# A change to a kernel

A Trainium2 kernel in raw Bass. Each change is traced through the code before it is run; then its result is given, and at the end why.

## The inputs

From the reference program:

~~~python
D_MODEL = 2048
BATCH = 1
SEQ = 256
DEPTH = 2
EPS = 1e-5
ROPE_THETA = 500000.0
BLOCK = 128
NEG_INF = -1e30
SWA_WINDOW = 128
A_Q_HEADS = 16
A_KV_HEADS = 4
A_HEAD_DIM = 64
A_Q_COLS = A_Q_HEADS * A_HEAD_DIM
A_KV_COLS = A_KV_HEADS * A_HEAD_DIM
B_WIDTH = 1024
CONV_WIDTH = 3
IN0_SPLITS = [A_Q_COLS, A_Q_COLS + A_KV_COLS, A_Q_COLS + 2 * A_KV_COLS,
              A_Q_COLS + 2 * A_KV_COLS + B_WIDTH, A_Q_COLS + 2 * A_KV_COLS + 2 * B_WIDTH]
IN0_COLS = A_Q_COLS + 2 * A_KV_COLS + 3 * B_WIDTH
MIX0_WIDTH = A_Q_COLS + B_WIDTH
C_Q_RANK = 512
C_HEADS = 16
C_HEAD_DIM = 128
IDX_HEADS = 16
IDX_HEAD_DIM = 64
INDEX_TOPK = 256
IN1_SPLITS = [C_Q_RANK, C_Q_RANK + C_HEAD_DIM, C_Q_RANK + 2 * C_HEAD_DIM,
              C_Q_RANK + 2 * C_HEAD_DIM + IDX_HEAD_DIM]
IN1_COLS = C_Q_RANK + 2 * C_HEAD_DIM + IDX_HEAD_DIM + IDX_HEADS
UQ_COLS = C_HEADS * C_HEAD_DIM + IDX_HEADS * IDX_HEAD_DIM
MIX1_WIDTH = C_HEADS * C_HEAD_DIM
PEER_HEADS = 8
PEER_N_KEYS = 128
def setup_inputs(seed: int = 0) -> dict:
    key = jax.random.key(seed)
    ks = jax.random.split(key, 24)
    f32 = jnp.float32
    def nrm(k, shape, scale):
        return jax.random.normal(k, shape, f32) * scale
    def gain(k, n):
        return 1.0 + 0.02 * jax.random.normal(k, (n,), f32)
    return {
        'x': jax.random.normal(ks[0], (BATCH, SEQ, D_MODEL), f32),
        'positions': jnp.broadcast_to(jnp.arange(SEQ, dtype=jnp.int32), (BATCH, SEQ)),
        'norm_mix0': gain(ks[1], D_MODEL),
        'w_in0': nrm(ks[2], (D_MODEL, IN0_COLS), D_MODEL ** -0.5),
        'sinks0': nrm(ks[3], (A_Q_HEADS,), 0.5),
        'conv_w0': nrm(ks[4], (CONV_WIDTH, B_WIDTH), CONV_WIDTH ** -0.5),
        'w_out0': nrm(ks[5], (MIX0_WIDTH, D_MODEL), MIX0_WIDTH ** -0.5),
        'norm_ffn0': gain(ks[6], D_MODEL),
        'peer_wq0': nrm(ks[7], (D_MODEL, PEER_HEADS * PEER_QDIM), D_MODEL ** -0.5),
        'peer_keys0': nrm(ks[8], (PEER_HEADS, 2, PEER_N_KEYS, PEER_HALF), PEER_HALF ** -0.5),
        'peer_u0': nrm(ks[9], (PEER_EXPERTS, D_MODEL), D_MODEL ** -0.5),
        'peer_v0': nrm(ks[10], (PEER_EXPERTS, D_MODEL), 0.25),
        'norm_mix1': gain(ks[11], D_MODEL),
        'w_in1': nrm(ks[12], (D_MODEL, IN1_COLS), D_MODEL ** -0.5),
        'g_qa1': gain(ks[13], C_Q_RANK),
        'w_uq1': nrm(ks[14], (C_Q_RANK, UQ_COLS), C_Q_RANK ** -0.5),
        'w_out1': nrm(ks[15], (MIX1_WIDTH, D_MODEL), MIX1_WIDTH ** -0.5),
        'norm_ffn1': gain(ks[16], D_MODEL),
        'peer_wq1': nrm(ks[17], (D_MODEL, PEER_HEADS * PEER_QDIM), D_MODEL ** -0.5),
        'peer_keys1': nrm(ks[18], (PEER_HEADS, 2, PEER_N_KEYS, PEER_HALF), PEER_HALF ** -0.5),
        'peer_u1': nrm(ks[19], (PEER_EXPERTS, D_MODEL), D_MODEL ** -0.5),
        'peer_v1': nrm(ks[20], (PEER_EXPERTS, D_MODEL), 0.25),
        'norm_final': gain(ks[21], D_MODEL),
    }
def setup_inputs(seed=0):
    import zlib
    import numpy as np
    out = dict(_drawn_inputs(seed))
    spreads = {}
    factors = {'sinks0': 3.546, 'g_qa1': 2.877, 'norm_ffn1': 3.737, 'norm_final': 2.76}
    for name, (base, spread) in spreads.items():
        noise = np.random.default_rng([zlib.crc32(name.encode()), seed]).standard_normal(out[name].shape)
        drawn = base * np.exp(spread * noise) if base else spread * noise
        out[name] = __import__('jax').numpy.asarray(drawn.astype(out[name].dtype))
    for name, factor in factors.items():
        out[name] = (out[name] * factor).astype(out[name].dtype)
    return out
~~~

## The kernel

This version passes the check below. Parts that the changes do not touch are left out, as marked.

~~~python
from contextlib import ExitStack
import numpy as np
import concourse.bass as bass
from concourse import mybir
P = 128
D = 2048
T = 256
NB = T // P
KT_ = D // P
CH = 512
EPS = 1e-5
NEG = -1e30
TAKEN = -3e38
ROPE_THETA = 500000.0
HALF_ROT = 16
CONV_COLS = 1024
Q_RANK = 512
IN1_COLS = 848
TOPK_KEYS = 64
HEADS = 16
PEER_H = 8
PEER_K = 16
NKEY = 128
SLOTS = PEER_H * PEER_K
RING = 8
WSLOTS = 4
TRANSPOSES = [("h0", 0, 8), ("qk0", 0, 6), ("keys0", 0, 4), ("h1", 0, 4), ("h1", 1, 4)] + [
    (name, b, n) for b in (0, 1) for name, n in (("h2", 4), ("cq", 1), ("qk1", 7), ("keys1", 4), ("h3", 4))]
LARGE = [("in0_qkv", 0, 6, 3), ("in0_conv", 0, 12, 0), ("out0", 0, 8, 4)]
SMALL = [("wq0", 0, 16, 4), ("out0", 1, 16, 4), ("wq0", 1, 16, 4)] + [
    (name, b, tiles, chunks) for b in (0, 1)
    for name, tiles, chunks in (("in1", 8, 2), ("uq", 6, 6), ("out1", 16, 4), ("wq1", 16, 4))]
CONV_ORDER = (2, 3, 4, 5, 0, 1)
HALVES = 2 * len(CONV_ORDER)
CONV_BESIDE = [(2, 3), (4, 5), (6,), (7,), (8,), (9,), (10,), (11,)]
NORMS = [(0, (0, 1)), (1, (0,)), (1, (1,)), (2, (0,)), (3, (0,)), (2, (1,)), (3, (1,)),
         (4, (0,)), (4, (1,))]
HEAD_OF_PLACE = [(0, 2, 1, 3), (0, 1, 2, 3)]
def ahead(table, name, b):
    return table[:[row[:2] for row in table].index((name, b))]
def tr_before(name, b=0):
    return sum(row[2] for row in ahead(TRANSPOSES, name, b))
def tiles_before(name, b=0):
    return sum(row[2] for row in ahead(LARGE if (name, b) in [r[:2] for r in LARGE] else SMALL, name, b))
def chunk_before(name, b=0):
    return sum(row[3] for row in ahead(LARGE + SMALL, name, b))
def copied_before(name, b=0):
    return sum(row[3] for row in ahead(LARGE + SMALL, name, b) if not row[0].startswith("out"))
def added_before(name, b=0):
    return 2 + sum(row[3] for row in ahead(LARGE + SMALL, name, b) if row[0].startswith("out"))
def gains_loaded(n):
    return 1 + sum(NORMS[i][0] != NORMS[i - 1][0] for i in range(1, n + 1))
def norm_before(n):
    return sum(len(blocks) for _, blocks in NORMS[:n])
def program(nc, x, positions, norm_mix0, w_in0, sinks0, conv_w0, w_out0, norm_ffn0, peer_wq0,
            peer_keys0, peer_u0, peer_v0, norm_mix1, w_in1, g_qa1, w_uq1, w_out1, norm_ffn1,
            peer_wq1, peer_keys1, peer_u1, peer_v1, norm_final, out):
    fp32 = mybir.dt.float32
    bf16 = mybir.dt.bfloat16
    u32 = mybir.dt.uint32
    i32 = mybir.dt.int32
    ALU = mybir.AluOpType
    ACT = mybir.ActivationFunctionType
    AX = mybir.AxisListType
    ctx = ExitStack()
    with ctx:
        def sb(name, shape, dt=fp32):
            return ctx.enter_context(nc.sbuf_tensor(name, shape, dt))
        def sem(name):
            return ctx.enter_context(nc.semaphore(name))
        X = sb("X", [P, NB, D])
        H = sb("H", [P, NB, D])
        HT = sb("HT", [P, KT_, T])
        MT = sb("MT", [P, KT_, T])
        PR = sb("PR", [P, 9216])
        A = sb("A", [P, 4096])
        ring = sb("ring", [P, RING, D])
# ... lines 78 to 80 left out
        KT = sb("KT", [P, 1024])
        ident = sb("ident", [P, P])
        band = sb("band", [P, T])
        keep = sb("keep", [P, T])
        VB = sb("VB", [P, NB, P])
# ... lines 86 to 102 left out
        gate = sb("gate", [P, NB, SLOTS])
# ... lines 104 to 106 left out
        wgt = sb("wgt", [P, SLOTS])
        ps = ctx.enter_context(nc.psum_tensor("ps", [P, 8 * 512], fp32))
        def flat(t):
            return t[:, :, :].rearrange("p a b -> p (a b)")
        Hf, MTf = flat(H), flat(MT)
        QKV = PR[:, 0:3072].rearrange("p (b n) -> p b n", b=NB)
        GATES = PR[:, 3072:9216].rearrange("p (g t) -> p g t", t=T)
        PKT0 = PR[:, 4096:6144].rearrange("p (g n) -> p g n", n=NKEY)
        PKN0 = Hf[:, 2048:4096].rearrange("p (g n) -> p g n", n=NKEY)
        C1, UQ = PR[:, 0:IN1_COLS], PR[:, IN1_COLS:IN1_COLS + 3072]
        PQT = PR[:, 0:2048].rearrange("p (g t) -> p g t", t=P)
        PKT1 = PR[:, 2048:4096].rearrange("p (g n) -> p g n", n=NKEY)
        IQT = PR[:, 8192:9216].rearrange("p (g t) -> p g t", t=P)
# ... lines 120 to 123 left out
        MTB = MTf.rearrange("p (b k t) -> p b k t", b=NB, t=P)
# ... lines 125 to 128 left out
        SC = [[A[:, 0:1024], A[:, 1024:2048]], [A[:, 0:1024]] * 2]
        PT = [[A[:, 2048:3072], A[:, 3072:4096]], [A[:, 1024:2048]] * 2]
        SC, PT = ([[t.rearrange("p (h k) -> p h k", h=4) for t in pair] for pair in both] for both in (SC, PT))
        IXL = A[:, 0:1024].rearrange("p (h k) -> p h k", h=4)
        ixsum = A[:, 1024:1024 + T]
        junk = kdup[:, :].bitcast(bf16)
        def inA(at, groups, n):
            return A[:, at:at + groups * n].rearrange("p (g n) -> p g n", n=n)
        top_s, top_i = inA(0, 2 * PEER_H, PEER_K), inA(256, 2 * PEER_H, PEER_K).bitcast(u32)
        best_s, best_j = inA(512, PEER_H, PEER_K), inA(640, PEER_H, PEER_K).bitcast(u32)
        gelu = A[:, 1280:1280 + SLOTS]
        half_j, half_i = inA(768, 2, SLOTS).bitcast(u32), inA(1024, 2, SLOTS)
        wring = ring[:, :, :].rearrange("p (s two) n -> p s (two n)", two=2)
        def wtile(slot):
            return wring[:, slot, :].rearrange("p (k n) -> p k n", n=CH)
        def small(t):
            return t.rearrange("p (k n) -> p k n", n=CH)
        tiles_l0 = [small(t) for t in (PR[:, 2048:4096], PR[:, 6144:8192], A[:, 2048:4096], HTf[:, 2048:4096])]
        tiles_l1 = [small(t) for t in (PR[:, 4096:6144], PR[:, 6144:8192], A[:, 2048:4096], MTf[:, 2048:4096])]
        def bank(i, n=1, w=512):
            return ps[:, i * 512:(i + n - 1) * 512 + w]
        last_h, last_x = bank(0, 4), bank(4, 4)
        x_loaded, gain_loaded, small_loaded = sem("x_loaded"), sem("gain_loaded"), sem("small_loaded")
        keys_loaded, out_stored = sem("keys_loaded"), sem("out_stored")
        w_loaded = [sem(f"w_loaded{i}") for i in range(WSLOTS)]
        w_used = sem("w_used")
        s_loaded = [sem(f"s_loaded{i}") for i in range(WSLOTS)]
        s_used = sem("s_used")
        keys1_loaded = sem("keys1_loaded")
# ... lines 158 to 174 left out
        part_read = sem("part_read")
        heads_routed = sem("heads_routed")
        landed = [sem(f"landed{i}") for i in range(RING)]
        ring_free = sem("ring_free")
        dots_saved, dots_ready, gelu_ready = sem("dots_saved"), sem("dots_ready"), sem("gelu_ready")
        lifted = sem("lifted")
        vec_step, act_step, pool_step = sem("vec_step"), sem("act_step"), sem("pool_step")
        gains = [norm_mix0, norm_ffn0, norm_mix1, norm_ffn1, norm_final]
        keys_dram = [peer_keys0, peer_keys1]
        u_dram, v_dram = [peer_u0, peer_u1], [peer_v0, peer_v1]
        def transposes(stage, b=0):
            def pack(srcs, dst):
                return [(srcs[i:i + 4], dst(i)) for i in range(0, len(srcs), 4)]
            def cols(t, n, at=0):
                return [t[:, at + k * P:at + (k + 1) * P] for k in range(n)]
            if stage == "h0":
# ... lines 191 to 214 left out
            def load_qkv_tile(n):
                sp.dma_start(wtile(n % WSLOTS), w_in0.rearrange("(h k p) n -> h p k n", h=2, p=P)
                             [n % 2][:, :, (n // 2) * CH:(n // 2 + 1) * CH]).then_inc(w_loaded[n % WSLOTS], 16)
# ... lines 218 to 228 left out
            def load_chunks(n0, w, c0, chunks):
                w = w.rearrange("(h k p) n -> h p k n", h=2, p=P)
                with sp.Fori(0, chunks // 2) as i:
                    for c in range(2):
                        for h in range(2):
                            n = n0 + 2 * c + h
                            sp.wait_ge(w_used, i * 4 + (n - WSLOTS + 1))
                            sp.dma_start(wtile(n % WSLOTS), w[h][:, :, bass.ds((i * 2 + (c0 + c)) * CH, CH)]
                                         ).then_inc(w_loaded[n % WSLOTS], 16)
            def load_gain(n):
                sp.wait_ge(h_ready, norm_before(n))
                sp.dma_start(gain[:, :], gains[NORMS[n][0]].partition_broadcast(P)).then_inc(gain_loaded, 16)
# ... lines 241 to 249 left out
            def load_quarters(name, b, w, tiles):
                w = w.rearrange("(q k p) n -> q p k n", q=4, p=P)
                n0 = tiles_before(name, b)
                with sp.Fori(0, 4) as i:
                    for q in range(4):
                        slot = (n0 + q) % WSLOTS
                        sp.wait_ge(s_used, i * 4 + (n0 + q + 1))
                        sp.dma_start(tiles[slot], w[q][:, :, bass.ds(i * CH, CH)]).then_inc(s_loaded[slot], 16)
# ... lines 258 to 290 left out
        def _(pool):
            steps = [0]
            def link(ins):
                steps[0] += 1
                ins.then_inc(pool_step, 1)
                pool.wait_ge(pool_step, steps[0])
            nc.gpsimd.iota(iota16[:, :], pattern=[[1, PEER_K]], base=0, channel_multiplier=0,
                           allow_small_or_imprecise_dtypes=True)
            nc.gpsimd.memset(ident[:, :], 0.0)
            link(nc.gpsimd.memset(band[:, :], 0.0))
            nc.gpsimd.affine_select(out=ident[:, :], in_=ident[:, :], compare_op=ALU.not_equal, fill=1.0,
                                    base=0, pattern=[[-1, P]], channel_multiplier=1)
            nc.gpsimd.affine_select(out=band[:, 0:P], in_=band[:, 0:P], compare_op=ALU.is_gt, fill=NEG,
                                    base=0, pattern=[[1, P]], channel_multiplier=-1)
            nc.gpsimd.affine_select(out=band[:, P:T], in_=band[:, P:T], compare_op=ALU.is_ge, fill=NEG,
                                    base=0, pattern=[[-1, P]], channel_multiplier=1).then_inc(consts_ready, 1)
            bg, cg, hx = (GATES[:, 8 * i:8 * i + 8, :] for i in range(3))
            tmp = Hf[:, 0:2048].rearrange("p (g t) -> p g t", t=T)
            def tap(w):
                return conv_w[:, w, :].unsqueeze(2).broadcast_to([P, 8, T])
            pool.wait_ge(small_loaded, 64)
            pool.wait_ge(half_copied, 8)
            link(nc.gpsimd.tensor_tensor(cg, cg, hx, ALU.mult))
            nc.gpsimd.tensor_tensor(hx, cg, tap(2), ALU.mult)
            link(nc.gpsimd.tensor_tensor(tmp, cg, tap(1), ALU.mult))
            link(nc.gpsimd.tensor_tensor(hx[:, :, 1:T], hx[:, :, 1:T], tmp[:, :, 0:T - 1], ALU.add))
            link(nc.gpsimd.tensor_tensor(tmp, cg, tap(0), ALU.mult))
            link(nc.gpsimd.tensor_tensor(hx[:, :, 2:T], hx[:, :, 2:T], tmp[:, :, 0:T - 2], ALU.add))
            pool.wait_ge(half_copied, HALVES)
            hx, bg = (t.rearrange("p g (b t) -> p g b t", b=NB) for t in (hx, bg))
            nc.gpsimd.tensor_tensor(MTB[:, :, 8:16, :].rearrange("p b g t -> p g b t"), hx, bg,
                                    ALU.mult).then_inc(conv_done, 1)
            pool.wait_ge(pv_done, 8)
            pool.wait_ge(conv_done, 1)
            pool.dma_start(PKN0, peer_keys0.rearrange("h c n d -> n (h c) d")).then_inc(keys_loaded, 16)
            def gather(layer, b, table, phase):
                for n in range(SLOTS):
                    if phase == 0 and n % PEER_K == 0:
                        pool.wait_ge(heads_routed, n // PEER_K + 1)
                    pool.wait_ge(ring_free, phase * SLOTS + n + 1)
                    pool.indirect_dma_start(ring[:, n % RING, :], None, table,
                                            bass.IndirectOffsetOnAxis(eidx[:, b, n:n + 1], 0)
                                            ).then_inc(landed[n % RING], 16)
            pool.wait_ge(w_used, sum(row[2] for row in LARGE))
            for layer in range(2):
                for b in range(NB):
                    if layer or b:
                        pool.wait_ge(routed, layer * NB + b + 1)
                    gather(layer, b, u_dram[layer], layer * 4 + b * 2)
                    gather(layer, b, v_dram[layer], layer * 4 + b * 2 + 1)
        @block.scalar
        def _(act):
            steps = [0]
            def link(ins):
                steps[0] += 1
                ins.then_inc(act_step, 1)
                act.wait_ge(act_step, steps[0])
            def squares(n):
                for b in NORMS[n][1]:
                    nc.scalar.activation(H[:, b, :], X[:, b, :], ACT.Square,
                                         accum_out=stat[:, 0, b:b + 1]).then_inc(sq_done, 1)
                act.wait_ge(var_ready, n + 1)
                bs = slice(NORMS[n][1][0], NORMS[n][1][-1] + 1)
                nc.scalar.activation(stat[:, 3, bs], stat[:, 2, bs], ACT.Sqrt).then_inc(root_ready, 1)
            def copy_transposes(stage, b=0):
                n0 = tr_before(stage, b)
                for n, (srcs, dst) in enumerate(transposes(stage, b)):
                    act.wait_ge(tr_done, n0 + n + 1)
                    nc.scalar.copy(dst, bank(n, w=len(srcs) * P).rearrange("p (g n) -> p g n", n=P)).then_inc(tr_copied, 1)
            def copy_queries(name, b):
                m0 = chunk_before(name, b)
                with act.Fori(0, 2) as i:
                    for c in range(2):
                        act.wait_ge(chunk_done, i * 2 + (m0 + c + 1))
                        src = bank(4 * ((m0 + c) % 2), 4).rearrange("p (g n) -> p g n", n=512)[:, :, 0:P]
                        nc.scalar.copy(PQT[:, bass.ds(i * 8 + c * 4, 4), :], src).then_inc(chunk_copied, 1)
            def exps(layer, q):
                act.wait_ge(sc_read, q + 1)
                pr, nk = q % 2, (q % 8) // 4 + 1
                s = SC[layer][pr]
                for h in range(4):
                    last = nc.scalar.activation(s[:, h, 0:nk * P], s[:, h, 0:nk * P], ACT.Exp,
                                                bias=soft[:, pr, 0, h:h + 1], accum_out=soft[:, pr, 1, h:h + 1])
                if layer == 0:
                    last = nc.scalar.activation(soft[:, pr, 3, :], soft[:, pr, 2, :], ACT.Exp)
                last.then_inc(exp_done, 1)
            def copy_out(layer, q):
                pr, b, g, nk = q % 2, (q % 8) // 4, q % 4, (q % 8) // 4 + 1
                act.wait_ge(pt_done, q + 1)
                if layer == 1 or q >= 2:
                    act.wait_ge(pv_done, q - 1 + layer)
                src = bank(2, 2).rearrange("p (h n) -> p h n", h=4)[:, :, 0:nk * P]
                nc.scalar.copy(PT[layer][pr][:, :, 0:nk * P], src).then_inc(pt_copied, 1)
                act.wait_ge(pv_done, q + 1)
                n = (2, 4)[layer]
                dst = MT1[:, 4 * g:4 * g + 4, :] if layer else MTB[:, b, 2 * g:2 * g + 2, :]
                nc.scalar.copy(dst, bank(4 + pr, w=n * P).rearrange("p (h n) -> p h n", h=n)).then_inc(pv_copied, 1)
            def gate_exp(layer, b):
                act.wait_ge(best_ready, layer * NB + b + 1)
                nc.scalar.activation(gate[:, b, :], gate[:, b, :], ACT.Exp).then_inc(gexp_done, 1)
            def gelus(layer, b):
                act.wait_ge(dots_ready, layer * NB + b + 1)
                nc.scalar.activation(gelu[:, :], dots[:, :], ACT.Gelu).then_inc(gelu_ready, 1)
            act.wait_ge(x_loaded, 32)
            squares(0)
            copy_transposes("h0")
            act.wait_ge(angles_ready, 1)
            nc.scalar.activation(sinT[:, :, :], ang[:, :, :], ACT.Sin)
            nc.scalar.activation(cosT[:, :, :], ang[:, :, :], ACT.Sin, scale=0.5).then_inc(sines_ready, 1)
            for c in range(3):
                act.wait_ge(chunk_done, c + 1)
                for b in range(NB):
                    last = nc.scalar.copy(QKV[:, b, c * CH:(c + 1) * CH], bank(4 * (c % 2) + b))
                last.then_inc(chunk_copied, 1)
            def copy_half(n):
                act.wait_ge(half_done, n + 1)
                g = 4 * CONV_ORDER[n // 2] + 2 * (n % 2)
                nc.scalar.copy(GATES[:, g:g + 2, :], bank(6 + n % 2).rearrange("p (g t) -> p g t", t=T)
                               ).then_inc(half_copied, 1)
# ... lines 410 to 419 left out
            for b in range(NB):
                act.wait_ge(chunk_added, added_before("out0", b) + 4)
                squares(1 + b)
                if b == 0:
                    copy_transposes("keys0")
                copy_transposes("h1", b)
                copy_queries("wq0", b)
                if b:
                    gelus(0, 0)
                gate_exp(0, b)
            def copy_token_chunk(m, dst, width=CH):
                act.wait_ge(chunk_done, m + 1)
                nc.scalar.copy(dst, bank(4 * (m % 2), w=width)).then_inc(chunk_copied, 1)
            for b in range(NB):
                act.wait_ge(ring_free, RING + 2 * SLOTS * (b + 1))
                squares(3 + 2 * b)
                copy_transposes("h2", b)
                m0 = chunk_before("in1", b)
                copy_token_chunk(m0, C1[:, 0:CH])
                act.wait_ge(chunk_done, m0 + 2)
                nc.scalar.copy(VB[:, b, :], bank(4 * ((m0 + 1) % 2))[:, P:2 * P])
                copy_token_chunk(m0 + 1, C1[:, CH:IN1_COLS], IN1_COLS - CH)
                act.wait_ge(chunk_copied, copied_before("uq", b))
                nc.scalar.activation(A[:, 0:CH], C1[:, 0:CH], ACT.Square,
                                     accum_out=stat[:, 0, b:b + 1]).then_inc(cq_sq, 1)
                act.wait_ge(cq_var, b + 1)
                nc.scalar.activation(stat[:, 3, b:b + 1], stat[:, 2, b:b + 1], ACT.Sqrt).then_inc(cq_root, 1)
                copy_transposes("cq", b)
# ... lines 448 to 454 left out
                gelus(b, 1 - b)
                copy_transposes("keys1", b)
                act.wait_ge(chunk_added, added_before("out1", b) + 4)
                squares(4 + 2 * b)
                copy_transposes("h3", b)
                copy_queries("wq1", b)
                gate_exp(1, b)
            act.wait_ge(routed, 4)
            for c in range(4):
                nc.scalar.copy(bank(c), H[:, 1, c * CH:(c + 1) * CH]).then_inc(lifted, 1)
            for c in range(4):
                nc.scalar.copy(bank(4 + c), X[:, 1, c * CH:(c + 1) * CH]).then_inc(lifted, 1)
            act.wait_ge(ring_free, RING + 6 * SLOTS)
            squares(7)
            gelus(1, 1)
            act.wait_ge(ring_free, RING + 8 * SLOTS)
            nc.scalar.activation(H[:, 1, :], last_x, ACT.Square, accum_out=stat[:, 0, 1:2]).then_inc(sq_done, 1)
            act.wait_ge(var_ready, 9)
            nc.scalar.activation(stat[:, 3, 1:2], stat[:, 2, 1:2], ACT.Sqrt).then_inc(root_ready, 1)
        @block.tensor
        def _(pe):
            def transpose_stage(stage, b=0):
                n0 = tr_before(stage, b)
                banks = transposes(stage, b)
                for n, (srcs, dst) in enumerate(banks):
                    for i, s in enumerate(srcs):
                        last = nc.tensor.transpose(ps[:, n * 512 + i * P:n * 512 + (i + 1) * P], s, ident[:, :])
                    last.then_inc(tr_done, 1)
                pe.wait_ge(tr_copied, n0 + len(banks))
            def chunk_ends(used, count):
                pe.wait_ge(used, count)
                pe.nop(nofuse=True).then_inc(chunk_done, 1)
            def chunk_tile(m, tile, lhs, k0, count, width=CH, tokens=None):
                for k in range(tile.shape[1]):
                    kk = k0 + k
# ... lines 490 to 499 left out
            def conv_half(n):
                n0 = tiles_before("in0_conv") + n // 2 * 2
                if n >= 2:
                    pe.wait_ge(half_copied, n - 1)
                for g in (0, 1):
                    at = (6 + n % 2) * 512 + g * T
                    for t in range(2):
                        slot = (n0 + t) % WSLOTS
                        pe.wait_ge(w_loaded[slot], 16 * ((n0 + t) // WSLOTS + 1))
                        for k in range(8):
                            c = (n % 2 * 2 + g) * P
                            last = nc.tensor.matmul(ps[:, at:at + T], wtile(slot)[:, k, c:c + P], HT[:, 8 * t + k, :],
                                                    start=(t == k == 0), stop=(t == 1 and k == 7))
                        if n % 2 and g:
                            last.then_inc(w_used, 1)
                if n % 2:
                    pe.wait_ge(w_used, n0 + 2)
                    pe.nop(nofuse=True).then_inc(half_done, 1)
                else:
                    last.then_inc(half_done, 1)
            def out0_loop():
                n0, m0, done = tiles_before("out0"), chunk_before("out0"), added_before("out0")
                with pe.Fori(0, 2) as i:
                    for c in range(2):
                        pe.wait_ge(chunk_added, i * 2 + (done + c - 1))
                        for t in range(2):
                            n = n0 + 2 * c + t
                            if t:
                                pe.wait_ge(conv_done, 1)
                            pe.wait_ge(w_loaded[n % WSLOTS], i * 16 + 16 * (n // WSLOTS + 1))
                            chunk_tile(m0 + c, wtile(n % WSLOTS), MTB[:, 0, :, :], 8 * t, KT_).then_inc(w_used, 1)
                        chunk_ends(w_used, i * 4 + (n0 + 2 * c + 2))
            def small_loop(name, b, tiles, lhs, tokens, drained, d0):
                n0, m0 = tiles_before(name, b), chunk_before(name, b)
                with pe.Fori(0, 2) as i:
                    for c in range(2):
                        pe.wait_ge(drained, i * 2 + (d0 + c - 1))
                        for t in range(4):
                            n = n0 + 4 * c + t
                            pe.wait_ge(s_loaded[n % WSLOTS], i * 32 + 16 * (n // WSLOTS + 1))
                            chunk_tile(m0 + c, tiles[n % WSLOTS], lhs, 4 * t, KT_, tokens=tokens).then_inc(s_used, 1)
                        chunk_ends(s_used, i * 8 + (WSLOTS + n0 + 4 * c + 4))
# ... lines 542 to 556 left out
            def values(layer, q):
                pr, b, g, nk = q % 2, (q % 8) // 4, q % 4, (q % 8) // 4 + 1
                pe.wait_ge(prob_ready, q + 1)
                if q >= 1:
                    pe.wait_ge(pt_copied, q)
                for i in range(4):
                    for kb in range(nk):
                        last = nc.tensor.transpose(ps[:, 1024 + i * T + kb * P:1024 + i * T + (kb + 1) * P],
                                                   SC[layer][pr][:, i, kb * P:(kb + 1) * P], ident[:, :])
                last.then_inc(pt_done, 1)
                pe.wait_ge(pt_copied, q + 1)
                if q >= 2:
                    pe.wait_ge(pv_copied, q - 1)
                for i in range(4):
                    h = 4 * g + HEAD_OF_PLACE[layer][i]
                    for kb in range(nk):
                        if layer == 0:
                            r = 64 * (h % 2)
                            c = (4 + pr) * 512 + (h % 4 // 2) * P
                            o = ps[r:r + 64, c:c + P]
                            lhs = QKV[:, kb, 1280 + g * 64:1280 + (g + 1) * 64]
                        else:
                            o = ps[:, (4 + pr) * 512 + i * P:(4 + pr) * 512 + (i + 1) * P]
                            lhs = VB[:, kb, :]
                        last = nc.tensor.matmul(o, lhs, PT[layer][pr][:, i, kb * P:(kb + 1) * P],
                                                start=(kb == 0), stop=(kb == nk - 1))
                last.then_inc(pv_done, 1)
            def attention(layer, q0, n):
                scores(layer, q0)
                for q in range(q0, q0 + n):
                    if q + 1 < q0 + n:
                        scores(layer, q + 1)
                    if layer == 0:
                        for half in CONV_BESIDE[q]:
                            conv_half(half)
                    values(layer, q)
                pe.wait_ge(pv_copied, q0 + n)
            def key_scores(keys, count):
                for g in range(2 * PEER_H):
                    last = nc.tensor.matmul(ps[:, g * NKEY:(g + 1) * NKEY], PQT[:, g, :], keys[:, g, :],
                                            start=True, stop=True)
                last.then_inc(rs_done, 1)
                pe.wait_ge(routed, count)
            def queries_and_scores():
                n, m0, c0 = tiles_before("wq0", 0), chunk_before("wq0"), copied_before("wq0")
                for c in range(4):
                    if c >= 2:
                        pe.wait_ge(part_read, c - 1)
                    for t in range(4):
                        pe.wait_ge(s_loaded[n % WSLOTS], 16 * (n // WSLOTS + 1))
                        chunk_tile(m0 + c, tiles_l0[n % WSLOTS], HT1, 4 * t, KT_, tokens=P).then_inc(s_used, 1)
                        n += 1
                    chunk_ends(s_used, WSLOTS + n)
                    pe.wait_ge(chunk_copied, c0 + c + 1)
                    for g in range(4):
                        at = 2048 * ((m0 + c) % 2) + g * NKEY
                        last = nc.tensor.matmul(ps[:, at:at + NKEY], PQT[:, 4 * c + g, :], PKT0[:, 4 * c + g, :],
                                                start=True, stop=True)
                    last.then_inc(rs_done, 1)
                pe.wait_ge(part_read, 4)
# ... lines 617 to 641 left out
            small_loop("out0", 1, tiles_l0, MTB[:, 1, :, :], None, chunk_added, added_before("out0", 1))
            pe.wait_ge(chunk_added, added_before("out0", 1) + 4)
            pe.wait_ge(h_ready, norm_before(3))
            transpose_stage("h1", 1)
            small_loop("wq0", 1, tiles_l0, HT1, P, chunk_copied, copied_before("wq0", 1))
            pe.wait_ge(chunk_copied, copied_before("wq0", 1) + 4)
            key_scores(PKT0, 2)
            for b in range(NB):
                n, m, done = tiles_before("in1", b), chunk_before("in1", b), copied_before("in1", b)
                pe.wait_ge(h_ready, norm_before(4 + 2 * b))
                transpose_stage("h2", b)
                for c, width in enumerate((CH, IN1_COLS - CH)):
                    for t in range(4):
# ... lines 655 to 687 left out
                transpose_stage("keys1", b)
                pe.wait_ge(h_ready, norm_before(5 + 2 * b))
                transpose_stage("h3", b)
                done = copied_before("wq1", b)
                small_loop("wq1", b, tiles_l1, HT1, P, chunk_copied, done)
                pe.wait_ge(chunk_copied, done + 4)
                key_scores(PKT1, 3 + b)
        @block.vector
        def _(dve):
            steps = [0]
            V = nc.vector
            def link(ins):
                steps[0] += 1
                ins.then_inc(vec_step, 1)
                dve.wait_ge(vec_step, steps[0])
            V.memset(max8[:, :], 0.0).then_inc(ring_free, RING)
            V.memset(wgt[:, :], 0.0).then_inc(chunk_added, 2)
            def inverse_root(bs, width, summed, n_sum, var, root, n):
                st = [stat[:, i, bs] for i in range(6)]
                dve.wait_ge(summed, n_sum)
                link(V.tensor_scalar(st[1], st[0], 1.0 / width, EPS, ALU.mult, ALU.add))
                V.reciprocal(st[2], st[1]).then_inc(var, 1)
                dve.wait_ge(root, n)
                link(V.tensor_tensor(st[4], st[3], st[3], ALU.mult))
                link(V.tensor_tensor(st[4], st[4], st[1], ALU.mult))
                link(V.tensor_scalar(st[4], st[4], -0.5, 1.5, ALU.mult, ALU.add))
                link(V.tensor_tensor(st[5], st[3], st[4], ALU.mult))
            def norm(n):
                blocks = NORMS[n][1]
                inverse_root(slice(blocks[0], blocks[-1] + 1), D, sq_done, norm_before(n + 1), var_ready,
                             root_ready, n + 1)
                dve.wait_ge(gain_loaded, 16 * gains_loaded(n))
                for b in blocks:
                    V.scalar_tensor_tensor(out=H[:, b, :], in0=last_x if n == 8 else X[:, b, :],
                                           scalar=stat[:, 5, b:b + 1],
                                           in1=gain[:, :], op0=ALU.mult, op1=ALU.mult).then_inc(h_ready, 1)
                dve.wait_ge(h_ready, norm_before(n + 1))
# ... lines 725 to 758 left out
            def normalise(layer, q):
                pr, nk = q % 2, (q % 8) // 4 + 1
                dve.wait_ge(exp_done, q + 1)
                den = soft[:, pr, 1, :]
                if layer == 0:
                    link(V.tensor_tensor(den, den, soft[:, pr, 3, :], ALU.add))
                link(V.reciprocal(soft[:, pr, 5, :], den))
                s = SC[layer][pr][:, :, 0:nk * P]
                V.tensor_tensor(s, s, soft[:, pr, 5, :].unsqueeze(2).broadcast_to([P, 4, nk * P]),
                                ALU.mult).then_inc(prob_ready, 1)
# ... lines 769 to 829 left out
            def gates(layer, b):
                gt = gate[:, b, :].rearrange("p (h k) -> p h k", k=PEER_K)
                dve.wait_ge(gexp_done, layer * NB + b + 1)
                link(V.reduce_sum(gsum[:, 0, :], gt, AX.X))
                link(V.reciprocal(gsum[:, 1, :], gsum[:, 0, :]))
                V.tensor_tensor(gt, gt, gsum[:, 1, :].unsqueeze(2).broadcast_to([P, PEER_H, PEER_K]),
                                ALU.mult).then_inc(routed, 1)
                dve.wait_ge(routed, layer * NB + b + 1)
            def route(layer, b):
                dve.wait_ge(rs_done, layer * NB + b + 4)
                s = ps[:, 0:2048].rearrange("p (g n) -> p g n", n=NKEY)
                rest = MTf[:, 0:2048]
                yield from experts(b, 0, PEER_H, s, rest.rearrange("p (g n) -> p g n", n=NKEY),
                                   MTf[:, 2048:4096], PR[:, 6144:8192], rest)
                yield
                gates(layer, b)
            def first_route(c):
# ... lines 847 to 857 left out
                for n in (5, 5, 3):
# ... lines 859 to 862 left out
                    yield
            def dot(b, phase, i, s, to):
                dve.wait_ge(ring_free, i * PEER_K + (phase * SLOTS + s + RING))
                dve.wait_ge(landed[s % RING], i * 32 + 16 * (phase * SLOTS // RING + s // RING + 1))
                V.tensor_tensor_reduce(out=junk, in0=ring[:, s % RING, :],
                                       in1=last_h if phase == 6 else H[:, b, :], scale=1.0, scalar=0.0,
                                       op0=ALU.mult, op1=ALU.add, accum_out=to).then_inc(ring_free, 1)
            def weigh(b, phase, i, s, weight):
                dve.wait_ge(ring_free, i * PEER_K + (phase * SLOTS + s + RING))
                dve.wait_ge(landed[s % RING], i * 32 + 16 * (phase * SLOTS // RING + s // RING + 1))
                acc = last_x if phase == 7 else X[:, b, :]
                V.scalar_tensor_tensor(out=acc, in0=ring[:, s % RING, :], scalar=weight, in1=acc,
                                       op0=ALU.mult, op1=ALU.add).then_inc(ring_free, 1)
            def expert_dots(layer, b, phase, between=None):
                o = layer * NB + b
                if between:
                    for n in range(SLOTS):
                        dot(b, phase, n // PEER_K, n % PEER_K, dots[:, n:n + 1])
                        if n % 4 == 3:
                            between(n // 4)
                else:
                    with dve.Fori(0, PEER_H) as i:
                        for s in range(PEER_K):
                            if s == 0:
                                dve.wait_ge(dots_saved, i + 1)
                                dve.nop(nofuse=True)
                            dot(b, phase, i, s, dots16[:, s:s + 1])
                        dve.wait_ge(ring_free, i * PEER_K + (phase * SLOTS + PEER_K + RING))
                        V.tensor_copy(dots[:, bass.ds(i * PEER_K, PEER_K)], dots16[:, :]).then_inc(dots_saved, 1)
                    dve.wait_ge(dots_saved, PEER_H + 1)
                dve.wait_ge(ring_free, (phase + 1) * SLOTS + RING)
                V.tensor_copy(wgt[:, 0:1], dots[:, 0:1]).then_inc(dots_ready, 1)
                dve.wait_ge(gelu_ready, o + 1)
                link(V.tensor_tensor(wgt[:, :], gelu[:, :], gate[:, b, :], ALU.mult))
            def expert_sum(b, phase, between=None):
                if between:
                    for n in range(SLOTS):
                        weigh(b, phase, n // PEER_K, n % PEER_K, wgt[:, n:n + 1])
                        if n % 4 == 3:
                            between(n // 4)
                else:
                    with dve.Fori(0, PEER_H) as i:
                        for s in range(PEER_K):
                            weigh(b, phase, i, s, wgt[:, bass.ds(i * PEER_K + s, 1)])
                dve.wait_ge(ring_free, (phase + 1) * SLOTS + RING)
            V.memset(dots16[:, :], 0.0).then_inc(dots_saved, 1)
            norm(0)
            dve.wait_ge(small_loaded, 64)
            link(V.tensor_copy(pos_f[:, :], pos_i[:, :]))
            V.tensor_copy(sinks[:, :].rearrange("p (g o e) -> p g o e", o=2, e=2),
                          sinks_in[:, :].rearrange("p (g e o) -> p g o e", o=2, e=2))
            for i in range(HALF_ROT):
# ... lines 915 to 923 left out
            for c in (c1, c2, c3):
                link(V.scalar_tensor_tensor(out=ang[:, :, :], in0=turns[:, :, :], scalar=-c, in1=ang[:, :, :],
                                            op0=ALU.mult, op1=ALU.add))
            V.tensor_scalar(ang[:, :, :], ang[:, :, :], 3.1415925, -3.1415925, ALU.min, ALU.max).then_inc(angles_ready, 1)
            dve.wait_ge(sines_ready, 1)
            link(V.tensor_tensor(cosT[:, :, :], cosT[:, :, :], cosT[:, :, :], ALU.mult))
# ... lines 930 to 954 left out
            def index_group(b, g):
                n = (b + 1) * P
                dve.wait_ge(ix_done, 4 * b + g + 1)
                src = ps[:, (g % 2) * 1024:(g % 2 + 1) * 1024].rearrange("p (h k) -> p h k", h=4)[:, :, 0:n]
                V.scalar_tensor_tensor(out=IXL[:, :, 0:n], in0=src, scalar=0.0,
                                       in1=iw[:, b, 4 * g:4 * g + 4].unsqueeze(2).broadcast_to([P, 4, n]),
                                       op0=ALU.max, op1=ALU.mult).then_inc(ix_read, 1)
                dve.wait_ge(ix_read, 4 * b + g + 1)
                link(V.reduce_sum((ixsum if g else score)[:, 0:n], IXL[:, :, 0:n].rearrange("p h k -> p k h"), AX.X))
                if g:
                    link(V.tensor_tensor(score[:, 0:n], score[:, 0:n], ixsum[:, 0:n], ALU.add))
# ... lines 966 to 974 left out
                def heads(v, dim):
                    return v.rearrange("p (b h d) -> p b h d", b=1, d=dim)
# ... lines 977 to 1007 left out
            def out_pieces(layer, b):
                m0 = chunk_before(f"out{layer}", b)
                for c in range(4):
                    dve.wait_ge(chunk_done, m0 + c + 1)
                    cols = X[:, b, c * CH:(c + 1) * CH]
                    V.tensor_tensor(cols, bank(4 * ((m0 + c) % 2)), cols, ALU.add).then_inc(chunk_added, 1)
                    yield
                dve.wait_ge(chunk_added, added_before(f"out{layer}", b) + 4)
                norm(4 + 2 * b if layer else 2)
                yield
                yield from route(layer, b)
            def block_pieces(b):
                yield from mix_pieces(b)
                yield
                yield from out_pieces(1, b)
            def paced(pieces, at, finish=True):
                def between(place):
                    if place in at:
                        next(pieces, None)
                    if finish and place == SLOTS // 4 - 1:
                        for _ in pieces:
                            pass
                return between
            MIX_AT = (0, 6, 11, 12) + tuple(range(14, 26)) + (30,)
            OUT_AT = (1, 3, 5, 6) + tuple(range(15, 21)) + (22, 23, 24, 25, 26, 28, 29)
            def first_pieces():
                for c in range(1, 4):
                    yield from first_route(c)
                yield from out_pieces(0, 1)
            pieces = first_pieces()
            expert_dots(0, 0, 0, paced(pieces, tuple(range(9)) + (12, 14, 16, 18, 19), finish=False))
            expert_sum(0, 1, paced(pieces, range(0, 26, 2)))
            for b in range(NB):
                pieces = block_pieces(b)
                expert_dots(b, 1 - b, 2 + 2 * b, paced(pieces, MIX_AT, finish=False))
                expert_sum(1 - b, 3 + 2 * b, paced(pieces, OUT_AT))
            norm(7)
            dve.wait_ge(lifted, 8)
            expert_dots(1, 1, 6)
            expert_sum(1, 7)
            norm(8)
NAMES = ["x", "positions", "norm_mix0", "w_in0", "sinks0", "conv_w0", "w_out0", "norm_ffn0", "peer_wq0",
         "peer_keys0", "peer_u0", "peer_v0", "norm_mix1", "w_in1", "g_qa1", "w_uq1", "w_out1", "norm_ffn1",
         "peer_wq1", "peer_keys1", "peer_u1", "peer_v1", "norm_final"]
def kernel(**inputs):
# ... lines 1053 to 1056 left out
    for name in NAMES:
        a = np.ascontiguousarray(inputs[name])
        arrays[f"in_{name}"] = a
        args.append(nc.dram_tensor(f"in_{name}", a.shape, mybir.dt.from_np(a.dtype), kind="ExternalInput").ap())
    args.append(nc.dram_tensor("out", (1, T, D), mybir.dt.float32, kind="ExternalOutput").ap())
# ... lines 1062 to 1065 left out
~~~

## The check

Each version is built for the chip and then run in the instruction-level simulator with its race detector on. The run must end, and the outputs must be finite and agree with the reference within bounds. A version can fail by a data race, a semaphore race, a deadlock, NaN or inf, wrong values, a read of memory that it has not written, or a refusal by the build. The simulator fills memory that was never written with NaN and refuses most reads of bytes that still belong to an earlier tile.

## Change 1, to the kernel above

~~~diff
--- before.py
+++ after.py
@@ -35,6 +35,9 @@
 CONV_BESIDE = [(2, 3), (4, 5), (6,), (7,), (8,), (9,), (10,), (11,)]
 NORMS = [(0, (0, 1)), (1, (0,)), (1, (1,)), (2, (0,)), (3, (0,)), (2, (1,)), (3, (1,)),
          (4, (0,)), (4, (1,))]
+SHARED = {1: 4, 3: 60, 5: 60}
+DVE_COLS = 1024
+DIAGS = 8
 HEAD_OF_PLACE = [(0, 2, 1, 3), (0, 1, 2, 3)]
 def ahead(table, name, b):
     return table[:[row[:2] for row in table].index((name, b))]
@@ -50,6 +53,8 @@
     return 2 + sum(row[3] for row in ahead(LARGE + SMALL, name, b) if row[0].startswith("out"))
 def gains_loaded(n):
     return 1 + sum(NORMS[i][0] != NORMS[i - 1][0] for i in range(1, n + 1))
+def shared_before(phase, n=0):
+    return sum(SLOTS - j for p, j in SHARED.items() if p < phase) + (max(n - SHARED[phase], 0) if phase in SHARED else 0)
 def norm_before(n):
     return sum(len(blocks) for _, blocks in NORMS[:n])
 def program(nc, x, positions, norm_mix0, w_in0, sinks0, conv_w0, w_out0, norm_ffn0, peer_wq0,
@@ -148,6 +153,10 @@
         def bank(i, n=1, w=512):
             return ps[:, i * 512:(i + n - 1) * 512 + w]
         last_h, last_x = bank(0, 4), bank(4, 4)
+        part = bank(4, 2)
+        diag = [t[:, at + i * P:at + (i + 1) * P] for t, at in ((KT, 512), (A, 1408)) for i in range(DIAGS // 2)]
+        def landings(phase, n):
+            return 16 * ((phase * SLOTS + n) // RING + 1)
         x_loaded, gain_loaded, small_loaded = sem("x_loaded"), sem("gain_loaded"), sem("small_loaded")
         keys_loaded, out_stored = sem("keys_loaded"), sem("out_stored")
         w_loaded = [sem(f"w_loaded{i}") for i in range(WSLOTS)]
@@ -178,6 +187,7 @@
         ring_free = sem("ring_free")
         dots_saved, dots_ready, gelu_ready = sem("dots_saved"), sem("dots_ready"), sem("gelu_ready")
         lifted = sem("lifted")
+        wgt_ready, diag_ready, pe_freed, merged = sem("wgt_ready"), sem("diag_ready"), sem("pe_freed"), sem("merged")
         vec_step, act_step, pool_step = sem("vec_step"), sem("act_step"), sem("pool_step")
         gains = [norm_mix0, norm_ffn0, norm_mix1, norm_ffn1, norm_final]
         keys_dram = [peer_keys0, peer_keys1]
@@ -328,6 +338,9 @@
                     if phase == 0 and n % PEER_K == 0:
                         pool.wait_ge(heads_routed, n // PEER_K + 1)
                     pool.wait_ge(ring_free, phase * SLOTS + n + 1)
+                    at = phase * SLOTS + n - RING
+                    if at >= 0 and shared_before(at // SLOTS, at % SLOTS + 1):
+                        pool.wait_ge(pe_freed, shared_before(at // SLOTS, at % SLOTS + 1))
                     pool.indirect_dma_start(ring[:, n % RING, :], None, table,
                                             bass.IndirectOffsetOnAxis(eidx[:, b, n:n + 1], 0)
                                             ).then_inc(landed[n % RING], 16)
@@ -391,6 +404,14 @@
             def gelus(layer, b):
                 act.wait_ge(dots_ready, layer * NB + b + 1)
                 nc.scalar.activation(gelu[:, :], dots[:, :], ACT.Gelu).then_inc(gelu_ready, 1)
+            def diagonals(phase, n0, n1):
+                act.wait_ge(wgt_ready, (phase + 1) // 2)
+                for n in range(n0, n1):
+                    k = shared_before(phase, n)
+                    if k >= DIAGS:
+                        act.wait_ge(pe_freed, k - DIAGS + 1)
+                    nc.scalar.activation(diag[k % DIAGS], ident[:, :], ACT.Identity,
+                                         scale=wgt[:, n:n + 1]).then_inc(diag_ready, 1)
             act.wait_ge(x_loaded, 32)
             squares(0)
             copy_transposes("h0")
@@ -426,12 +447,15 @@
                 copy_queries("wq0", b)
                 if b:
                     gelus(0, 0)
+                    diagonals(1, SHARED[1], 88)
                 gate_exp(0, b)
+                if b:
+                    diagonals(1, 88, SLOTS)
             def copy_token_chunk(m, dst, width=CH):
                 act.wait_ge(chunk_done, m + 1)
                 nc.scalar.copy(dst, bank(4 * (m % 2), w=width)).then_inc(chunk_copied, 1)
             for b in range(NB):
-                act.wait_ge(ring_free, RING + 2 * SLOTS * (b + 1))
+                act.wait_ge(merged, b + 1)
                 squares(3 + 2 * b)
                 copy_transposes("h2", b)
                 m0 = chunk_before("in1", b)
@@ -458,14 +482,16 @@
                 squares(4 + 2 * b)
                 copy_transposes("h3", b)
                 copy_queries("wq1", b)
+                diagonals(3 + 2 * b, SHARED[3 + 2 * b], 112)
                 gate_exp(1, b)
+                diagonals(3 + 2 * b, 112, SLOTS)
             act.wait_ge(routed, 4)
             for c in range(4):
                 nc.scalar.copy(bank(c), H[:, 1, c * CH:(c + 1) * CH]).then_inc(lifted, 1)
+            act.wait_ge(merged, 3)
+            squares(7)
             for c in range(4):
                 nc.scalar.copy(bank(4 + c), X[:, 1, c * CH:(c + 1) * CH]).then_inc(lifted, 1)
-            act.wait_ge(ring_free, RING + 6 * SLOTS)
-            squares(7)
             gelus(1, 1)
             act.wait_ge(ring_free, RING + 8 * SLOTS)
             nc.scalar.activation(H[:, 1, :], last_x, ACT.Square, accum_out=stat[:, 0, 1:2]).then_inc(sq_done, 1)
@@ -591,11 +617,23 @@
                             conv_half(half)
                     values(layer, q)
                 pe.wait_ge(pv_copied, q0 + n)
-            def key_scores(keys, count):
+            def weigh_part(phase):
+                n0 = SHARED[phase]
+                for n in range(n0, SLOTS):
+                    k = shared_before(phase, n)
+                    pe.wait_ge(diag_ready, k + 1)
+                    pe.wait_ge(landed[n % RING], landings(phase, n))
+                    for c in range(2):
+                        at = DVE_COLS + c * CH
+                        last = nc.tensor.matmul(bank(4 + c), diag[k % DIAGS], ring[:, n % RING, at:at + CH],
+                                                start=(n == n0), stop=(n == SLOTS - 1))
+                    last.then_inc(pe_freed, 1)
+            def key_scores(keys, count, phase):
                 for g in range(2 * PEER_H):
                     last = nc.tensor.matmul(ps[:, g * NKEY:(g + 1) * NKEY], PQT[:, g, :], keys[:, g, :],
                                             start=True, stop=True)
                 last.then_inc(rs_done, 1)
+                weigh_part(phase)
                 pe.wait_ge(routed, count)
             def queries_and_scores():
                 n, m0, c0 = tiles_before("wq0", 0), chunk_before("wq0"), copied_before("wq0")
@@ -645,7 +683,7 @@
             transpose_stage("h1", 1)
             small_loop("wq0", 1, tiles_l0, HT1, P, chunk_copied, copied_before("wq0", 1))
             pe.wait_ge(chunk_copied, copied_before("wq0", 1) + 4)
-            key_scores(PKT0, 2)
+            key_scores(PKT0, 2, 1)
             for b in range(NB):
                 n, m, done = tiles_before("in1", b), chunk_before("in1", b), copied_before("in1", b)
                 pe.wait_ge(h_ready, norm_before(4 + 2 * b))
@@ -691,7 +729,7 @@
                 done = copied_before("wq1", b)
                 small_loop("wq1", b, tiles_l1, HT1, P, chunk_copied, done)
                 pe.wait_ge(chunk_copied, done + 4)
-                key_scores(PKT1, 3 + b)
+                key_scores(PKT1, 3 + b, 3 + 2 * b)
         @block.vector
         def _(dve):
             steps = [0]
@@ -870,8 +908,9 @@
             def weigh(b, phase, i, s, weight):
                 dve.wait_ge(ring_free, i * PEER_K + (phase * SLOTS + s + RING))
                 dve.wait_ge(landed[s % RING], i * 32 + 16 * (phase * SLOTS // RING + s // RING + 1))
-                acc = last_x if phase == 7 else X[:, b, :]
-                V.scalar_tensor_tensor(out=acc, in0=ring[:, s % RING, :], scalar=weight, in1=acc,
+                cols = DVE_COLS if i * PEER_K + s >= SHARED.get(phase, SLOTS) else D
+                acc = last_x if phase == 7 else X[:, b, 0:cols]
+                V.scalar_tensor_tensor(out=acc, in0=ring[:, s % RING, 0:cols], scalar=weight, in1=acc,
                                        op0=ALU.mult, op1=ALU.add).then_inc(ring_free, 1)
             def expert_dots(layer, b, phase, between=None):
                 o = layer * NB + b
@@ -893,7 +932,8 @@
                 dve.wait_ge(ring_free, (phase + 1) * SLOTS + RING)
                 V.tensor_copy(wgt[:, 0:1], dots[:, 0:1]).then_inc(dots_ready, 1)
                 dve.wait_ge(gelu_ready, o + 1)
-                link(V.tensor_tensor(wgt[:, :], gelu[:, :], gate[:, b, :], ALU.mult))
+                V.tensor_tensor(wgt[:, :], gelu[:, :], gate[:, b, :], ALU.mult).then_inc(wgt_ready, 1)
+                dve.wait_ge(wgt_ready, o + 1)
             def expert_sum(b, phase, between=None):
                 if between:
                     for n in range(SLOTS):
@@ -905,6 +945,11 @@
                         for s in range(PEER_K):
                             weigh(b, phase, i, s, wgt[:, bass.ds(i * PEER_K + s, 1)])
                 dve.wait_ge(ring_free, (phase + 1) * SLOTS + RING)
+                if phase in SHARED:
+                    dve.wait_ge(pe_freed, shared_before(phase, SLOTS))
+                    cols = X[:, b, DVE_COLS:D]
+                    V.tensor_tensor(cols, part, cols, ALU.add).then_inc(merged, 1)
+                    dve.wait_ge(merged, (phase + 1) // 2)
             V.memset(dots16[:, :], 0.0).then_inc(dots_saved, 1)
             norm(0)
             dve.wait_ge(small_loaded, 64)
@@ -1042,8 +1087,9 @@
                 expert_dots(b, 1 - b, 2 + 2 * b, paced(pieces, MIX_AT, finish=False))
                 expert_sum(1 - b, 3 + 2 * b, paced(pieces, OUT_AT))
             norm(7)
+            dve.wait_ge(lifted, 4)
+            expert_dots(1, 1, 6)
             dve.wait_ge(lifted, 8)
-            expert_dots(1, 1, 6)
             expert_sum(1, 7)
             norm(8)
 NAMES = ["x", "positions", "norm_mix0", "w_in0", "sinks0", "conv_w0", "w_out0", "norm_ffn0", "peer_wq0",
~~~

### Trace

1. Hunks in order.
 - `SHARED`, `DVE_COLS = 1024`, `DIAGS = 8`, `shared_before`: build-time counts.
 - `part = bank(4, 2)`; `diag` tiles in `KT[:, 512:1024]` and `A[:, 1408:1920]`; `landings`.
 - New semaphores `wgt_ready`, `diag_ready`, `pe_freed`, `merged`.
 - Pool gather: an extra wait on `pe_freed`.
 - ACT `diagonals`: writes `diag`, reads `ident` and `wgt`; calls are placed around `gate_exp`.
 - ACT waits `merged` instead of `ring_free` before `squares(3 + 2b)`; at the tail `squares(7)` moves before the second lift.
 - PE `weigh_part` inside `key_scores`: banks 4 and 5, ring columns 1024 to 2047.
 - DVE `weigh` gets `cols`; `wgt_ready` replaces a link; `expert_sum` merges `part` into X; the tail waits on `lifted` are split.

2. Counts. The shared slots are 124, 68 and 68, so the totals after phases 1, 3 and 5 are 124, 192 and 260. Gather phase 1, n=11 has at=131, slot 3, `shared_before(1,4)` = 0, so no wait. At n=12 the overwritten slot is 4 and the wait is `pe_freed` >= 1. Phase 2, n=0 overwrites phase 1's slot 120 and waits for 117. At n=8, at lies in phase 2 and the wait is 124. Each value covers the PE reader of the overwritten ring buffer where it has one, while `ring_free` covers the DVE reader.

3. `landings(1, 4)` = 16*(132//8+1) = 272. DVE's wait for the same gather is 16*(16+0+1) = 272. The next gather on that slot waits for both readers, so no later increment can fill either wait.

4. Diagonal ring. For k=8 ACT waits `pe_freed` >= 1, and k=0 was the first matmul pair. For k=124 (phase 3, n=60) it waits for 117. The increment rides on the second matmul; the Trainium skill's TensorE page says matmuls complete in program order, so both reads are over. `diag_ready` k+1 orders the write before the read.

5. Does `wgt` change under ACT? `expert_sum` waits `pe_freed` >= `shared_before(phase, SLOTS)` before it returns, so every diagonal has been built and used before the next write of `wgt`. `wgt_ready` reaches 1, 2, 3, 4 for o=0..3; `diagonals` waits 1, 2, 3 for phases 1, 3, 5. These match.

6. Do the diagonals overlap other data? In A, `top_s` through `half_i` take 0 to 1279, `gelu` takes 1280 to 1407, and the diagonals take 1408 to 1919. Weight tiles begin at 2048. Layer 1's `PT` covers 1024 to 2047, but `pv_copied` ends the attention before `wq1`, and the earlier diagonals were consumed earlier on PE's queue. KT columns 512 and up in layer 1 depend on `transposes`, which is left out, so that place stays unjudged.

7. Banks 4 and 5. Before `key_scores` PE waits `chunk_copied`, so the query chunks have been read. DVE routing reads `ps[:, 0:2048]`, banks 0 to 3. The two open accumulation groups are in different banks, so neither `start` clears the other's bits. Each matmul is 512 fp32 columns, one bank. The merge waits for all of `pe_freed`. The next PE use waits `h_ready` for norm(3 + 2b), and DVE issues that after `merged`. In phase 5 ACT lifts X into banks 4 to 7 only after `merged` 3. This is ordered.

8. Can the engines wait in a circle in phase 1? `gelus(0, 0)` follows `copy_queries`, so block 1's queries are complete before phase 1 starts. `weigh_part(1)` can begin; gather 12 needs only `pe_freed` 1. `gate_exp(0, 1)` follows diagonal 87, k=83, which needs `pe_freed` 76, meaning n=79. That gather needs DVE past n=71, place 17. The last paced place is 24 and `finish` is 31; the yields of `experts` are left out, so the exact place of `gates` is not visible. Its final position in the piece list makes the circle unlikely.

9. Phases 3 and 5. Gather 68 needs PE to have finished n=60, hence DVE can reach n=67, place 16, before PE must start. PE starts after `h3` and `wq1`, thus after norm(4 + 2b). `OUT_AT` begins 1, 3, 5, 6, 15, 16: if its calls start with the four chunks, the norm after them falls at 15, and one leftover yield would put it at 16. Both fit. The count of `mix_pieces` is unseen. `gate_exp` after diagonal 111 needs DVE past n=95, place 23; `gates` is the last piece, near 29 or 31.

10. Tail. `expert_dots(1, 1, 6)` reads `last_h`, banks 0 to 3, after `lifted` 4. ACT meanwhile writes banks 4 to 7, which are other banks. `expert_sum(1, 7)` follows `lifted` 8. `squares(7)` and norm(7) touch block 0 only. `gelus(1, 1)` follows the lifts and waits on DVE, which needs nothing later from ACT. This closes.

11. Operand rules. The merge has one PSUM input and one SBUF input on the Vector engine. `ACT.Identity` with a [P, 1] `scale` is legal. PE reads SBUF and writes PSUM.

12. Does `weigh` build on each path? In phases 1, 3 and 5 `between` is given, so `i` is `n // PEER_K`, a Python integer. For phase 1, n=3 gives 3 >= 4 false, 2048 columns; n=4 gives 1024; n=127 gives 1024. These are right.

13. Phase 7 is `expert_sum(1, 7)` without `between`. It runs `with dve.Fori(0, PEER_H) as i`, so `i` is a loop register's value, one that needs `bass.ds(i * PEER_K + s, 1)`. The new line evaluates `i * PEER_K + s >= SHARED.get(phase, SLOTS)` in a Python conditional while the body is traced once. `SHARED.get(7, 128)` is 128, so the intended answer is false for all trips, yet nothing short-circuits on the phase first.

14. What can that comparison yield? Comparisons of runtime values are made to feed a conditional block, as in `tc.If(rv < n)`: they give a condition, not a Python boolean. If the value has no such operator or refuses truth testing, tracing raises. If the condition object counts as true, `cols` is 1024: `in0` is `ring[:, s, 0:1024]` while `out` and `in1` are `last_x`, 2048 columns of PSUM. Operands of 1024 and 2048 elements do not match in one `scalar_tensor_tensor`. Only a folding of the range 0..127 against 128 to false would escape, and no printed line shows such a folding.

15. Weighing. The ring, diagonal, bank and merge protocols close by their counts; the unseen KT columns and piece counts leave small doubt. The leading fault is the Python branch on a `Fori` value in `weigh` for phase 7. It is met while the kernel is being built, before any schedule matters, either as an error on the comparison or as mismatched shapes. The forecast is a refusal by the build; the escape is a comparison that evaluates to false.

Verdict before the run: the build refuses it (chance of passing: 30 in 100).

### Result

The version passed the check. It also gave the right result on a Trainium2 chip.

## Why change 1 passed

A near version failed with a data race:

~~~text
PsumBankConflict: PSUM bank conflict (core 0): Activation WRITE(ps) and the earlier PE WRITE(ps) both use PSUM bank 4, partitions 0-31, and nothing orders them: the earlier instruction is PE instruction #2989 and engine Activation is only synchronized with PE instructions through #2988.
Prior Instruction I-10231 :  PE Matmult wait:S[landed0]>=1536 out=[dt.float32@ps_set+2048:[[4096, 128], [1, 512]]] in=[dt.float32@ring_set+1024:[[16384, 128], [1, 512]], dt.float32@A_set+1408:[[4096, 128], [1, 128]]] start_tensor_calc=False stop_tensor_calc=False tile_size=(128, 128) tile_position=(0, 0) 
[cut]
~~~

From that version to this one:

~~~diff
--- before.py
+++ after.py
@@ -489,8 +489,8 @@
             for c in range(4):
                 nc.scalar.copy(bank(c), H[:, 1, c * CH:(c + 1) * CH]).then_inc(lifted, 1)
+            act.wait_ge(merged, 3)
+            squares(7)
             for c in range(4):
                 nc.scalar.copy(bank(4 + c), X[:, 1, c * CH:(c + 1) * CH]).then_inc(lifted, 1)
-            act.wait_ge(merged, 3)
-            squares(7)
             gelus(1, 1)
             act.wait_ge(ring_free, RING + 8 * SLOTS)
@@ -1088,6 +1088,7 @@
                 expert_sum(1 - b, 3 + 2 * b, paced(pieces, OUT_AT))
             norm(7)
+            dve.wait_ge(lifted, 4)
+            expert_dots(1, 1, 6)
             dve.wait_ge(lifted, 8)
-            expert_dots(1, 1, 6)
             expert_sum(1, 7)
             norm(8)
~~~

The riskiest place is the reuse of banks 4 and 5. `weigh_part(5)` accumulates there while ACT's tail lifts X into `bank(4 + c)`. `routed` 4 does not show that PE has finished: in `key_scores` PE issues `weigh_part(phase)` before `pe.wait_ge(routed, count)`, and DVE's `gates` runs inside phase 5.

The near version's message fits exactly. `landed0` >= 1536 is phase 5, n=120, so k=252 and k%8=4, which is `A` column 1408; `ps_set+2048` is bank 4. ACT's last diagonal, k=259, had waited only for `pe_freed` 252, which covers k=0 to 251. Nothing ordered the lift after the matmuls of k=252.

Here `act.wait_ge(merged, 3)` stands before the second lift. DVE raises `merged` to 3 only after `dve.wait_ge(pe_freed, shared_before(phase, SLOTS))`, 260 for phase 5, and by the instruction that reads `part`. Both PE's writes and DVE's read of banks 4 and 5 are therefore over. The rule is in the message and in the Trainium skill's PSUM page: two engines on one bank and quadrant must be ordered.

Moving `expert_dots(1, 1, 6)` ahead of `lifted` 8 is safe, because it reads `last_h`, banks 0 to 3, covered by `lifted` 4.

The trace in hindsight. Steps 13 to 15 went wrong. They took `i * PEER_K + s >= SHARED.get(phase, SLOTS)` on a `Fori` value to be either an error or a true condition, without any line that says so. The run shows that it builds. Since phase 7's `acc` stays the full `last_x` and the result is right, the comparison likely came out false; its mechanism is not printed. The printed arithmetic gave the reason to expect that: i is 0 to 7 and s is 0 to 15, so the value never exceeds 127, against 128. Step 14 named this escape and then gave it too little weight.

Step 7 did close the real risk with `merged` 3.

Step 8 checked one direction only. Diagonal 88 follows `gate_exp`, which waits `best_ready`, and gather 96 needs `pe_freed` 85, the matmuls of n=88. So `best_ready` must come before DVE needs slot 96, by place 23. In that direction a late piece makes a circle more likely, not less. Step 9 has the same gap: diagonal 112 follows `gate_exp`, and gather 120 needs the matmuls of n=112, so in phases 3 and 5 `best_ready` must come by place 29. The pass shows that the order holds in all three phases.

To carry over. When a new PE accumulation runs in banks that another engine later overwrites, check that the overwrite waits for the last matmul and the last reader, not for a semaphore raised while the accumulation is still open. A Python comparison on a loop value whose range decides it is weak ground alone for forecasting a build refusal.
